# A change to a kernel

A Trainium2 kernel in raw Bass for eight cores. Each change is traced through the code before it is run; then its result is given, and at the end why.

## The inputs

From the reference program:

~~~python
D_MODEL = 4096
BATCH = 1
SEQ = 256
DEPTH = 2
CHUNK = 64
N_META = 16
EPS = 1e-6
NEG_INF = -1e30
A_HEADS = 32
A_KV_HEADS = 4
HEAD_DIM = 64
A_WIDTH = A_HEADS * HEAD_DIM
KV_WIDTH = A_KV_HEADS * HEAD_DIM
WINDOW = 128
WINDOW_CHUNKS = WINDOW // CHUNK
POOL_WINDOWS = (2, 4, 8, 16)
B_GROUPS = len(POOL_WINDOWS)
B_WIDTH = D_MODEL - A_WIDTH
B_GROUP_WIDTH = B_WIDTH // B_GROUPS
C_WIDTH = D_MODEL
CONV_WIDTH = 31
REL_BUCKETS = 32
REL_MAX_DIST = 128
N_EVEN = (DEPTH + 1) // 2
N_ODD = DEPTH // 2
AB_IN = A_WIDTH + 2 * KV_WIDTH + A_WIDTH + B_WIDTH + B_WIDTH
AB_SPLITS = (A_WIDTH, A_WIDTH + KV_WIDTH, A_WIDTH + 2 * KV_WIDTH,
             2 * A_WIDTH + 2 * KV_WIDTH, 2 * A_WIDTH + 2 * KV_WIDTH + B_WIDTH)
C_IN = 3 * C_WIDTH
kernel_name = "hybrid_swa_pool_conformer_trunk"
_drawn_inputs = setup_inputs
def setup_inputs(seed: int = 0) -> dict:
    key = jax.random.key(seed)
    ks = jax.random.split(key, 20)
    f32 = jnp.float32
    nrm = lambda k, shape, s: jax.random.normal(k, shape, f32) * s
    return {
        "x": nrm(ks[0], (BATCH, SEQ, D_MODEL), 1.0),
        "meta_tokens": nrm(ks[1], (N_META, D_MODEL), 1.0),
        "norm_g": 1.0 + nrm(ks[2], (DEPTH, D_MODEL), 0.02),
        "final_norm_g": 1.0 + nrm(ks[3], (D_MODEL,), 0.02),
        "rel_bias": nrm(ks[4], (REL_BUCKETS, A_HEADS), 0.5),
        "w_in_ab": nrm(ks[5], (N_EVEN, D_MODEL, AB_IN), D_MODEL ** -0.5),
        "attn_sinks": nrm(ks[6], (N_EVEN, A_HEADS), 0.5),
        "w_pool": nrm(ks[7], (N_EVEN, B_GROUPS, B_GROUP_WIDTH, B_GROUP_WIDTH), B_GROUP_WIDTH ** -0.5),
        "pool_scale": 1.0 + nrm(ks[8], (N_EVEN, B_WIDTH), 0.05),
        "w_out_ab": nrm(ks[9], (N_EVEN, A_WIDTH + B_WIDTH, D_MODEL), (A_WIDTH + B_WIDTH) ** -0.5),
        "w_in_c": nrm(ks[10], (N_ODD, D_MODEL, C_IN), D_MODEL ** -0.5),
        "dw_w": nrm(ks[11], (N_ODD, CONV_WIDTH, C_WIDTH), CONV_WIDTH ** -0.5),
        "dw_b": nrm(ks[12], (N_ODD, C_WIDTH), 0.02),
        "ln_g": 1.0 + nrm(ks[13], (N_ODD, C_WIDTH), 0.02),
        "ln_b": nrm(ks[14], (N_ODD, C_WIDTH), 0.02),
        "w_out_c": nrm(ks[15], (N_ODD, C_WIDTH, D_MODEL), C_WIDTH ** -0.5),
    }
def setup_inputs(seed=0):
    import zlib
    import numpy as np
    out = dict(_drawn_inputs(seed))
    spreads = {}
    factors = {'norm_g': 3.877,
     'final_norm_g': 8.048,
     'attn_sinks': 64.0,
     'pool_scale': 3.112,
     'dw_b': 4.754,
     'ln_g': 38.569,
     'ln_b': 37.122}
    for name, (base, spread) in spreads.items():
        noise = np.random.default_rng([zlib.crc32(name.encode()), seed]).standard_normal(out[name].shape)
        drawn = base * np.exp(spread * noise) if base else spread * noise
        out[name] = __import__('jax').numpy.asarray(drawn.astype(out[name].dtype))
    for name, factor in factors.items():
        out[name] = (out[name] * factor).astype(out[name].dtype)
    return out
~~~

## The kernel

This version passes the check below. Parts that the changes do not touch are left out, as marked.

~~~python
from contextlib import ExitStack
import math
import numpy as np
import concourse.bass as bass
from concourse import mybir
F32 = mybir.dt.float32
ALU = mybir.AluOpType
ACT = mybir.ActivationFunctionType
AX = mybir.AxisListType
P = 128
D = 4096
KB = D // P
META, SEQ, CHUNK = 16, 256, 64
HEADS, KV, HD = 32, 4, 64
SCALE = HD ** -0.5
TAPS = 31
POOL_W = (2, 4, 8, 16)
EPS = 1e-6
NEG = -1e30
CORES = 8
WORKERS = CORES // 2
NEW = SEQ // WORKERS
HOLD = 53
TG = 32
GROUPS = 3
OWN = GROUPS * TG
LEAD = 16
BAND = 3 * CHUNK
KEYS = BAND + META
OWN_AT = BAND - OWN
HN0 = OWN_AT - LEAD
HN = LEAD + OWN
SUMS = KEYS + GROUPS + 2
ROUNDS = 2 * GROUPS
HEADS_R = 4
PAIRS = 5
MORE = 5
ROW = 2
CH = 2048
STRIP = 512
STRIPS = CH // STRIP
UNITS = {"q": (1, 32), "kv": (1, 8), "ga": (1, 32), "gb": (1, 32), "u": (1, 32), "pool": (1, 4), "out0": (2, 32),
         "vg": (4, 32), "gc": (2, 32), "out1": (2, 32)}
STAGES = (("q", 0), ("ga", 0), ("gb", 0), ("u", 0), ("out0", 0), ("out0", 1), ("gc", 0),
          ("vg", 0), ("vg", 1), ("vg", 2), ("vg", 3), ("gc", 1), ("out1", 0), ("out1", 1))
NCH = {name: n for name, (_, n) in UNITS.items()}
CHUNKS = sum(k * n for k, n in UNITS.values())
POOL_AFTER = ("out0", 0, 7)
X_PARTS = ((0, 1), (1, 3)) + tuple((4 * g, 4) for g in range(1, 8))
X_BEFORE = {0: (0,), 1: (1,), 2: (2,), **{5 * g - 3 - (5 * g - 3) % 2: (g + 1,) for g in range(2, 8)}}
KV_AFTER = {("q", 0, 4 * j + 3): j for j in range(UNITS["kv"][1])}
COLS = {}
NCOL = 0
for _n, _k in (("g0", KB), ("mask", GROUPS * KEYS), ("inv", len(POOL_W) * OWN), ("sink", 2 * HEADS_R), ("g1", KB),
               ("lng", KB), ("lnb", KB), ("dwb", KB), ("pscale", KB // 2), ("dww", KB * TAPS)):
    COLS[_n] = NCOL
    NCOL += _k
EARLY = COLS["mask"]
MATS = ("ident", "same")
def streamed():
    order = []
    for name, k in STAGES:
        for j in range(NCH[name]):
            order.append((name, k, j))
            if (name, k, j) in KV_AFTER:
                order.append(("kv", 0, KV_AFTER[name, k, j]))
            if (name, k, j) == POOL_AFTER:
                order.extend(("pool", 0, i) for i in range(NCH["pool"]))
    return order
PLACE = {chunk: c for c, chunk in enumerate(streamed())}
def place(name, k, j):
    return PLACE[name, k, j]
def end(name, k):
    return place(name, k, NCH[name] - 1) + 1
POOL_FROM = place("gb", 0, 20)
ATTENDED = place("gb", 0, 22)
def loads():
    room = [[(0, CHUNKS)] for _ in range(PAIRS)] + [
        [(end("kv", 0), CHUNKS)],
        [(end("ga", 0), CHUNKS)],
        [(ATTENDED, CHUNKS)],
        [(end("kv", 0), end("pool", 0))],
        [(end("kv", 0), POOL_FROM), (end("pool", 0), end("gc", 0))]]
    free = [0] * len(room)
    out, slot, after = [], {}, {}
    c = 0
    while c < CHUNKS:
        open_ = {p: min(max(free[p], a) for a, b in spans if c + ROW <= b)
                 for p, spans in enumerate(room) if any(c + ROW <= b for _, b in spans)}
        pair = min(open_, key=lambda p: (open_[p], p))
        pairs = (pair,)
        n = ROW * len(pairs)
        after[c] = max(open_[p] for p in pairs)
        slot.update({c + i: ROW * pairs[0] + i for i in range(n)})
        out.extend([(c, 1), (c + 1, 1)] if c in (0, CHUNKS - 2) else [(c, n)])
        c += n
        for p in pairs:
            free[p] = c
    return out, slot, after
TRANSFERS, SLOT, USED_BEFORE = loads()
LANDED = {}
_count = [0] * ROW * (PAIRS + MORE)
for _c, _n in TRANSFERS:
    _count[SLOT[_c]] += 16
    LANDED.update({_c + _i: (SLOT[_c], _count[SLOT[_c]]) for _i in range(_n)})
def build(nc, works_in, wstream, xt, cols_in, bias_in, rows_in, mats_in, gf_in, out):
    with ExitStack() as ctx:
        def sb(name, shape):
            return ctx.enter_context(nc.sbuf_tensor(name, shape, F32))
        def sem(name):
            return ctx.enter_context(nc.semaphore(name))
        raw = sb("raw", [P, ROW * PAIRS, CH])
        cols = sb("cols", [P, NCOL])
        mats = sb("mats", [P, len(MATS), P])
        ones = sb("ones", [P, P])
        own_store = sb("own", [P, KB * HN])
# ... lines 117 to 129 left out
        def carver(store, size):
            at = 0
            def carve(n, start=None):
                nonlocal at
                at = (at if start is None else start) + n
                assert at <= size
                return store[:, at - n:at]
            return carve
        work = carver(sb("work", [P, 4 * KB * OWN]), 4 * KB * OWN)
        xT = work(KB * KEYS, 0).rearrange("p (k t) -> p k t", k=KB)
        sq = work(2 * 4 * KEYS).rearrange("p (s k t) -> p s k t", s=2, k=4)
        sq_sum = work(len(X_PARTS) * KEYS).rearrange("p (g t) -> p g t", g=len(X_PARTS))
        sq_all = work(2 * P)
        hp = work(2 * 4 * 4 * OWN, 4 * 2 * STRIP).rearrange("p (i f k t) -> p i f k t", i=2, f=4, k=4)
# ... lines 144 to 149 left out
        ycT = work(KB * NEW).rearrange("p (k t) -> p k t", k=KB)
        more_w = work(ROW * CH, 4 * 2 * STRIP + 2 * CH)
        more_h = work(ROW * CH, 0)
        more_p = work(ROW * CH)
        attn = carver(sb("attn", [P, 13952]), 13952)
        half = HEADS_R * KEYS
# ... lines 156 to 172 left out
        def bias_of(r, n):
            rows, first = (bias_first, 0) if r < 4 else (bias_last, 4)
            return rows[:, HEADS_R * (r - first):HEADS_R * (r - first + n), :]
        yT = attn(KB * OWN, 0).rearrange("p (k t) -> p k t", k=KB)
        yb = attn(GROUPS * STRIP).rearrange("p (g c) -> p g c", g=GROUPS)
        more_a = attn(2 * ROW * CH)
        junk = attn(STRIP)
        part = attn(4 * NEW).rearrange("p (i t) -> p i t", i=4)
# ... lines 181 to 186 left out
        sqc = [half.rearrange("p (k t) -> p k t", k=KB // 2)
               for half in (prod_store[:, 0:KB // 2 * NEW], attn(KB // 2 * NEW, 0))]
        rooms = [(0, raw[:, :, :].rearrange("p n w -> p (n w)")), (ROW * PAIRS, more_w), (ROW * (PAIRS + 1), more_a),
                 (ROW * (PAIRS + 3), more_h), (ROW * (PAIRS + 4), more_p)]
        def block_of(c, at, n):
            first, room = [r for r in rooms if r[0] <= SLOT[c]][-1]
            i = CH * (SLOT[c] - first) + at
            return room[:, i:i + n]
        ps = ctx.enter_context(nc.psum_tensor("ps", [P, 8, STRIP], F32))
        def col(name, i=0, n=1):
            return cols[:, COLS[name] + i:COLS[name] + i + n]
        def mat(name):
            return mats[:, MATS.index(name), :]
        def blocks(name, k0, n, t):
            return col(name, k0, n).unsqueeze(2).broadcast_to([P, n, t])
        raw_full = [sem(f"raw_full{s}") for s in range(ROW * (PAIRS + MORE))]
        chunks_used = sem("chunks_used")
        x_loaded = [sem(f"x_loaded{g}") for g in range(len(X_PARTS))]
        gain_in = sem("gain_loaded")
        cols_in_s = sem("columns_loaded")
        mats_in_s = sem("matrices_loaded")
# ... lines 208 to 220 left out
        hn_ready = sem("own_normalised")
        pooled = sem("pooled")
        q_copied = sem("q_copied")
        q_turned = sem("q_turned")
        qT_ready = sem("qT_ready")
        kT_ready = sem("kT_ready")
        vT_copied = sem("values_copied")
        v_turned = sem("values_turned")
        v_ready = sem("v_ready")
        s_done = sem("scores_done")
        s_out = sem("scores_out")
        nm_ready = sem("neg_max_ready")
        sd_ready = sem("sink_diff_ready")
        exp_done = sem("exp_done")
        p_turned = sem("probs_turned")
        pt_ready = sem("probs_t_ready")
        pv_done = sem("pv_done")
        ya_out = sem("attention_out")
        gate_a = sem("gate_a_ready")
        gate_b = sem("gate_b_ready")
        ya_ready = sem("ya_ready")
        yaT_ready = sem("yaT_ready")
        d_copied = sem("pooled_u_copied")
        d_turned = sem("pooled_u_turned")
        dT_ready = sem("pooled_u_t_ready")
        yb_ready = sem("yb_ready")
        ybT_ready = sem("ybT_ready")
        h_ready = sem("h_ready")
        h_squared = sem("h_squared")
        h1T_ready = sem("h1T_ready")
        rms1_mm = sem("rms1_summed")
        rms1_out = sem("rms1_added")
        rstd1_ready = sem("rstd1_ready")
        sig_done = sem("glu_sigmoid_ready")
        u_ready = sem("glu_ready")
        uT_ready = sem("glu_t_ready")
        conv_done = sem("conv_done")
        ln_mean_mm = sem("ln_mean_summed")
        parts_added = sem("ln_parts_added")
        centred = sem("ln_centred")
        squares_added = sem("ln_squares_added")
        ln_squared = sem("ln_squared")
        ln_var_mm = sem("ln_var_summed")
        ln_scaled = sem("ln_scaled")
        ln_silu = sem("ln_silu_ready")
        gate_c = sem("gate_c_ready")
        cT_ready = sem("gate_c_t_ready")
        yc_ready = sem("yc_ready")
        h2_squared = sem("h2_squared")
        h2_gained = sem("final_gain_applied")
        rms2_mm = sem("rms2_summed")
        rstd2_ready = sem("rstd2_ready")
        out_ready = [sem(f"out_ready{n}") for n in range(2)]
        out_done = sem("out_stored")
        dve_step = sem("dve_step")
        held = sem("held")
        block = ctx.enter_context(nc.Block())
        @block.sync
        def _(sp):
            with sp.If(sp.value_load(works_in, min_val=0, max_val=1) == 1):
                for c, n in TRANSFERS:
                    for part_ in X_BEFORE.get(c, ()):
                        k0, kn = X_PARTS[part_]
                        sp.dma_start(xT[:, k0:k0 + kn, :], xt[:, k0:k0 + kn, :]).then_inc(x_loaded[part_], 16)
                    if USED_BEFORE.get(c):
                        if SLOT[c] // ROW in (PAIRS, PAIRS + 3, PAIRS + 4):
                            sp.wait_ge(hn_ready, 4)
                        if SLOT[c] // ROW == PAIRS + 1:
                            sp.wait_ge(s_out, 4)
                        if SLOT[c] // ROW == PAIRS + 2:
                            sp.wait_ge(yaT_ready, GROUPS)
                        sp.wait_ge(chunks_used, USED_BEFORE[c])
                    sp.dma_start(block_of(c, 0, n * CH), wstream[:, c:c + n, :].rearrange("p n w -> p (n w)"))\
                        .then_inc(raw_full[SLOT[c]], 16)
                for g in range(2):
                    sp.wait_ge(out_ready[0], g + 1)
                    sp.dma_start(out[:, 0, g, :], o[:, 0, g, :]).then_inc(out_done, 16)
                sp.wait_ge(out_done, 64)
        @block.gpsimd
        def _(pool):
            with pool.If(pool.value_load(works_in, min_val=0, max_val=1) == 1):
                nc.gpsimd.memset(ones[:, :], 1.0).then_inc(ones_set, 1)
                nc.gpsimd.memset(sq_all[:, KEYS:], 1.0).then_inc(ones_set, 1)
                pool.wait_ge(bias_in_s, 32)
                pool.wait_ge(cols_in_s, 16)
                for g in range(GROUPS):
                    rows = bias_of(2 * g, 2)
                    nc.gpsimd.tensor_tensor(rows, rows,
                                            col("mask", KEYS * g, KEYS).unsqueeze(1).broadcast_to([P, 8, KEYS]),
                                            ALU.add).then_inc(bias_ready, 1)
        @block.tensor
        def _(pe):
            with pe.If(pe.value_load(works_in, min_val=0, max_val=1) == 1):
                def landed(c):
                    slot, count = LANDED[c]
                    pe.wait_ge(raw_full[slot], count)
                def unit(name, k, bank, stationary, groups, free=(), late=(), hooks=(), ready=(), onto=None):
                    hooks, ready = dict(hooks), dict(ready)
                    for j in range(NCH[name]):
                        for task in hooks.get(j, ()):
                            task()
                        if j == 0:
                            for s, n in free:
                                pe.wait_ge(s, n)
                            if onto is not None:
                                for i, g in enumerate(groups):
                                    nc.tensor.matmul(ps[:, bank + i, :], mat("ident"), onto(g), start=True, stop=False)
                        if j in ready:
                            pe.wait_ge(*ready[j])
                        c = place(name, k, j)
                        landed(c)
                        for i, g in enumerate(groups):
                            if j == 0 and i in late:
                                pe.wait_ge(*late[i])
                            for s in range(STRIPS):
                                mm = nc.tensor.matmul(ps[TG * s:TG * s + TG, bank + i, :], stationary(j, s, g),
                                                      block_of(c, STRIP * s, STRIP),
                                                      start=j == 0 and onto is None, stop=j == NCH[name] - 1)
                        mm.then_inc(chunks_used, 1)
                def own_x(kb, s, g):
                    return xT[:, kb, OWN_AT + TG * g:OWN_AT + TG * g + TG]
                def own(kb, s, g):
                    return hown[:, kb, LEAD + TG * g:LEAD + TG * g + TG]
                def input_sums():
                    pe.wait_ge(ones_set, 2)
                    pe.wait_ge(sq_total, 1)
                    nc.tensor.matmul(ps[:, 3, 0:KEYS], ones[:, :], sq_all[:, 0:KEYS], start=True, stop=True)
                    for g in range(GROUPS):
                        for s in range(STRIPS):
                            at = OWN_AT + TG * g
                            nc.tensor.matmul(ps[TG * s:TG * s + TG, 3, KEYS + g:KEYS + g + 1], sq_all[:, at:at + TG],
                                             ones[:, 0:1], start=True, stop=True)
                    for i in range(2):
# ... lines 354 to 357 left out
                def keys_values(j):
                    def task():
                        c = place("kv", 0, j)
                        landed(c)
                        for kb in range(4 * j, 4 * j + 4):
                            for b, bank in enumerate((6, 7, 4, 5)):
                                mm = nc.tensor.matmul(ps[:, bank, 0:KEYS], block_of(c, STRIP * (kb % 4) + P * b, P),
                                                      xT[:, kb, :], start=kb == 0, stop=kb == KB - 1)
                        mm.then_inc(chunks_used, 1)
                    return task
                def values_turn():
                    pe.wait_ge(vT_copied, 2)
                    pe.wait_ge(qT_ready, 2)
                    for b in range(2):
                        nc.tensor.transpose(ps[:, 7, P * b:P * b + P], vT[:, b, 0:P], mat("ident"))
                        tr = nc.tensor.transpose(ps[0:KEYS - P, 7, KV * HD + P * b:KV * HD + P * b + P],
                                                 vT[:, b, P:KEYS], mat("ident"))
                    tr.then_inc(v_turned, 1)
                def turn(bank, src, done, *waits):
                    def task():
                        for s, n in waits:
                            pe.wait_ge(s, n)
                        for b in range(4):
                            tr = nc.tensor.transpose(ps[:, bank, P * b:P * b + P], src[:, P * b:P * b + P],
                                                     mat("ident"))
                        tr.then_inc(done, 1)
                    return task
# ... lines 385 to 400 left out
                def probs_turn(r):
                    def task():
                        pe.wait_ge(exp_done, r + 1)
                        for e in range(HEADS_R):
                            nc.tensor.transpose(ps[:, 6, P * e:P * e + P], lg[:, e, 0:P], mat("ident"))
                            tr = nc.tensor.transpose(ps[0:KEYS - P, 7, P * e:P * e + P], lg[:, e, P:KEYS],
                                                     mat("ident"))
                        tr.then_inc(p_turned, 1)
                    return task
                def weighted_values(r):
                    def task():
                        pe.wait_ge(pt_ready, r + 1)
                        for e in range(HEADS_R):
                            par, b = e // 2, e % 2
                            for s in range(STRIPS):
                                out_ = ps[TG * s:TG * s + TG, 6, HD * (2 * b + par):HD * (2 * b + par) + HD]
                                lhs = slice(P * e + TG * s, P * e + TG * s + TG)
                                kv = slice(HD * s, HD * s + HD)
                                nc.tensor.matmul(out_, pt[:, 0, lhs], v[:, 0, kv], start=True, stop=False)
                                mm = nc.tensor.matmul(out_, pt[0:KEYS - P, 1, lhs], v[0:KEYS - P, 1, kv],
                                                      start=False, stop=True)
                        mm.then_inc(pv_done, 1)
                    return task
                def pool_products():
                    pe.wait_ge(dT_ready, GROUPS)
                    for j in range(NCH["pool"]):
                        c = place("pool", 0, j)
                        landed(c)
                        for g in range(GROUPS):
                            for s in range(STRIPS):
                                mm = nc.tensor.matmul(ps[TG * s:TG * s + TG, 3 + g, :], dT[:, g, j, TG * s:TG * s + TG],
                                                      block_of(c, STRIP * s, STRIP),
                                                      start=j == 0, stop=j == NCH["pool"] - 1)
                        mm.then_inc(chunks_used, 1)
                def hidden_sums():
                    pe.wait_ge(h_squared, 2 * GROUPS)
                    for n in range(2):
                        mm = nc.tensor.matmul(ps[:, 6, 0:GROUPS], mat("same"), ssq[:, n, :], start=n == 0, stop=n == 1)
                    mm.then_inc(rms1_mm, 1)
                def token_sums(parts, bank, done, *waits):
                    def task():
                        for s, n in waits:
                            pe.wait_ge(s, n)
                        for i, src in enumerate(parts):
                            mm = nc.tensor.matmul(ps[:, bank, 0:NEW], ones[:, :], src, start=i == 0,
                                                  stop=i == len(parts) - 1)
                        mm.then_inc(done, 1)
                    return task
                every = tuple(range(GROUPS))
                unit("q", 0, 0, own_x, every, ready={k0: (xg_ready, g + 1) for g, (k0, _) in enumerate(X_PARTS)},
                     hooks={**{4 * g + 4: [keys_values(g)] for g in range(7)}, 30: [input_sums]})
                keys_values(7)()
                pe.wait_ge(mats_in_s, 16)
                unit("ga", 0, 3, own, every, free=((var_ready, 1),), late={1: (vT_copied, 1), 2: (vT_copied, 2)},
                     ready={8 * i: (hn_ready, i + 1) for i in range(4)}, hooks={
                    2: [turn(6, q[:, 0, :], q_turned, (q_copied, 1), (kT_ready, 1))],
                    3: [turn(7, q[:, 1, :], q_turned, (q_copied, 2))],
                    5: [values_turn],
                    6: [turn(6, q[:, 2, :], q_turned, (q_copied, 3), (qT_ready, 1))],
                    9: [scores(0)], 12: [probs_turn(0)], 14: [weighted_values(0)],
                    16: [scores(1)], 19: [probs_turn(1)], 21: [weighted_values(1)],
                    23: [scores(2)], 26: [probs_turn(2)], 28: [weighted_values(2)], 30: [scores(3)]})
                unit("gb", 0, 0, own, every, free=((q_copied, 3),), hooks={
                    2: [probs_turn(3)], 4: [weighted_values(3)],
                    6: [scores(4)], 9: [probs_turn(4)], 11: [weighted_values(4)],
                    13: [scores(5)], 16: [probs_turn(5)], 18: [weighted_values(5)]})
                unit("u", 0, 3, lambda kb, s, g: hp[:, kb // 4 % 2, s, kb % 4, TG * g:TG * g + TG], every,
                     free=((gate_a, 3),), ready={4 * i: (pooled, i + 1) for i in range(8)})
                unit("out0", 0, 0, lambda kb, s, g: yT[:, kb, TG * g:TG * g + TG], every, free=((gate_b, 3),),
                     ready={0: (yaT_ready, 3), 16: (ybT_ready, 3)}, hooks={
                    2: [turn(6, d[:, 0, :], d_turned, (d_copied, 1))],
                    3: [turn(7, d[:, 1, :], d_turned, (d_copied, 2))],
                    5: [turn(6, d[:, 2, :], d_turned, (d_copied, 3), (dT_ready, 1))],
                    8: [pool_products]})
                unit("out0", 1, 3, lambda kb, s, g: yT[:, kb, TG * g:TG * g + TG], every, free=((yb_ready, 3),))
                def h1(kb, s, g):
                    return h1T[:, kb, TG * g:TG * g + TG]
                unit("gc", 0, 0, h1, every[1:], free=((h_ready, 3),), ready={0: (h1T_ready, 3), 16: (h1T_ready, 6)},
                     hooks={16: [hidden_sums]})
                unit("vg", 0, 3, h1, every, free=((h_ready, 6),))
                unit("vg", 1, 0, h1, every, free=((gate_c, 2),))
                unit("vg", 2, 3, h1, every, free=((u_ready, 3),))
                unit("vg", 3, 0, h1, every, free=((u_ready, 6),))
                unit("gc", 1, 3, h1, every[1:], free=((u_ready, 9),), hooks={
                    22: [token_sums([part[:, i, :] for i in range(4)], 7, ln_mean_mm, (parts_added, 4))],
                    25: [token_sums([part[:, i, :] for i in range(2)], 6, ln_var_mm, (squares_added, 2),
                                    (rms1_out, 1))]})
                def yc(kb, s, g):
                    return ycT[:, kb, TG * (g - 1):TG * g]
                unit("out1", 0, 0, yc, every[1:], free=((u_ready, 12),), onto=lambda g: h[:, g, 0, :],
                     ready={0: (yc_ready, 1), 16: (yc_ready, 2)})
                def first_sums():
                    pe.wait_ge(h2_squared, 2)
                    pe.wait_ge(centred, 1)
                    nc.tensor.matmul(ps[:, 7, 0:2], mat("same"), ss2[:, 0, :], start=True, stop=False)
                unit("out1", 1, 3, yc, every[1:], free=((gate_c, 4),), onto=lambda g: h[:, g, 1, :],
                     hooks={6: [first_sums]})
                pe.wait_ge(h2_squared, 4)
                nc.tensor.matmul(ps[:, 7, 0:2], mat("same"), ss2[:, 1, :], start=False, stop=True).then_inc(rms2_mm, 1)
        @block.vector
        def _(dve):
            works = dve.value_load(works_in, min_val=0, max_val=1)
            with dve.If(works == 0):
                idle = raw[0:1, :, :]
                nc.vector.memset(idle, 0.0).then_inc(held, 1)
                for i in range(HOLD):
                    dve.wait_ge(held, i + 1)
                    nc.vector.tensor_tensor(idle, idle, idle, ALU.mult).then_inc(held, 1)
                dve.wait_ge(held, HOLD + 1)
            with dve.If(works == 1):
                steps = 0
                def after(ins):
                    nonlocal steps
                    steps += 1
                    ins.then_inc(dve_step, 1)
                    return steps
                def variance(src, r):
                    nc.vector.tensor_scalar(r[:, 0, :], src, 1.0 / D, EPS, ALU.mult, ALU.add).then_inc(var_ready, 1)
                def inverse_root(k, r):
                    var, t, root = r[:, 0, :], r[:, 1, :], r[:, 2, :]
                    dve.wait_ge(root_ready, k)
                    n = after(nc.vector.reciprocal(root, root))
                    dve.wait_ge(dve_step, n)
                    n = after(nc.vector.tensor_tensor(t, root, root, ALU.mult))
                    dve.wait_ge(dve_step, n)
                    n = after(nc.vector.scalar_tensor_tensor(t, t, -0.5, var, ALU.mult, ALU.mult))
                    dve.wait_ge(dve_step, n)
                    return nc.vector.scalar_tensor_tensor(root, t, 1.5, root, ALU.add, ALU.mult)
                def pool_tokens(i):
                    k0 = 4 * i
                    if i == 0:
                        dve.wait_ge(chunks_used, POOL_FROM)
                    if i >= 2:
                        dve.wait_ge(pooled, i)
                        dve.wait_ge(chunks_used, place("u", 0, k0 - 5) + 1)
                    src = hown[:, k0:k0 + 4, :]
                    a, w = src, 1
                    for f in range(4):
                        while w < POOL_W[f]:
                            b = pb if a is pa else pa
                            n = after(nc.vector.tensor_tensor(b[:, :, 2 * w - 1:], a[:, :, 2 * w - 1:],
                                                              a[:, :, w - 1:HN - w], ALU.add))
                            dve.wait_ge(dve_step, n)
                            a, w = b, 2 * w
                        inv = col("inv", OWN * f, OWN).unsqueeze(1).broadcast_to([P, 4, OWN])
                        dst = hp[:, i % 2, f, :, :]
                        n = after(nc.vector.tensor_tensor(dst, a[:, :, LEAD:], inv, ALU.mult))
                        dve.wait_ge(dve_step, n)
                        ins = nc.vector.tensor_tensor(dst, dst, src[:, :, LEAD:], ALU.subtract)
                    ins.then_inc(pooled, 1)
                def softmax_max(r):
                    def two(x):
                        return x.rearrange("p (a b) -> p a b", a=2)
                    sink = col("sink", HEADS_R * (r % 2), HEADS_R)
                    dve.wait_ge(s_done, r + 1)
                    nc.vector.scalar_tensor_tensor(
                        lg.rearrange("p (a b) k -> p a (b k)", a=2), ps[:, 6:8, 0:2 * KEYS], SCALE,
                        bias_of(r, 1).rearrange("p (a b) k -> p a (b k)", a=2),
                        ALU.mult, ALU.add).then_inc(s_out, 1)
                    dve.wait_ge(s_out, r + 1)
                    i = after(nc.vector.tensor_reduce(mx, lg, AX.X, ALU.max))
                    dve.wait_ge(dve_step, i)
                    i = after(nc.vector.tensor_tensor(mx, mx, sink, ALU.max))
                    dve.wait_ge(dve_step, i)
                    nc.vector.tensor_scalar(nm, mx, -1.0, None, ALU.mult).then_inc(nm_ready, 1)
                    dve.wait_ge(nm_ready, r + 1)
                    nc.vector.tensor_tensor(sd, nm, sink, ALU.add).then_inc(sd_ready, 1)
                def softmax_sum(r):
                    dve.wait_ge(exp_done, r + 1)
                    i = after(nc.vector.tensor_tensor(tot, sm, es, ALU.add))
                    dve.wait_ge(dve_step, i)
                    return after(nc.vector.reciprocal(rec, tot))
                def attention_out(r, i):
                    dve.wait_ge(pv_done, r + 1)
                    dve.wait_ge(dve_step, i)
                    at = 256 * (r % 2)
                    nc.vector.tensor_tensor(
                        ya[:, r // 2, at:at + 256].rearrange("p (b a c) -> p b a c", b=2, a=2),
                        ps[:, 6, 0:256].rearrange("p (b a c) -> p b a c", b=2, a=2),
                        rec.rearrange("p (a b) -> p b a", a=2).unsqueeze(3).broadcast_to([P, 2, 2, HD]),
                        ALU.mult).then_inc(ya_out, 1)
                def group(x, k0, g, n=16):
                    return x[:, k0:k0 + n, TG * g:TG * g + TG]
                def turned(dst, src):
                    return nc.vector.transpose(dst, src.rearrange("p (b c) -> p b c", c=TG))
                dve.wait_ge(gain_in, 16)
                for g, (k0, n) in enumerate(X_PARTS):
                    dve.wait_ge(sq_ready, g + 1)
                    k = slice(k0, k0 + n)
                    nc.vector.tensor_tensor(xT[:, k, :], xT[:, k, :], blocks("g0", k0, n, KEYS), ALU.mult)\
                        .then_inc(xg_ready, 1)
                    nc.vector.tensor_reduce(sq_sum[:, g, :], sq[:, g % 2, 0:n, :].rearrange("p k t -> p t k"), AX.X,
                                            ALU.add).then_inc(sq_added, 1)
                dve.wait_ge(sq_added, len(X_PARTS))
                nc.vector.tensor_reduce(sq_all[:, 0:KEYS], sq_sum.rearrange("p g t -> p t g"), AX.X, ALU.add)\
                    .then_inc(sq_total, 1)
# ... lines 597 to 600 left out
                nc.vector.tensor_copy(rcol[:, :], root0[:, 2, KEYS:SUMS]).then_inc(rstd0_ready, 1)
                dve.wait_ge(xg_ready, len(X_PARTS))
                for i in range(4):
                    nc.vector.tensor_tensor(hown[:, 8 * i:8 * i + 8, :], xT[:, 8 * i:8 * i + 8, HN0:HN0 + HN],
                                            root0[:, 2, HN0:HN0 + HN].unsqueeze(1).broadcast_to([P, 8, HN]),
                                            ALU.mult).then_inc(hn_ready, 1)
# ... lines 607 to 641 left out
                def hidden(n):
                    dve.wait_ge(chunks_used, end("out0", n))
                    for g in range(GROUPS):
                        nc.vector.tensor_tensor(h[:, g, n, :], ps[:, 3 * n + g, :], h[:, g, n, :], ALU.add)\
                            .then_inc(h_ready, 1)
                def hidden_t(n):
                    i = 0
                    for g in range(GROUPS):
                        dve.wait_ge(h_ready, GROUPS * n + g + 1)
                        i = after(turned(group(h1T, 16 * n, g), h[:, g, n, :]))
                    for g in range(GROUPS):
                        dve.wait_ge(dve_step, i - GROUPS + 1 + g)
                        nc.vector.tensor_tensor(group(h1T, 16 * n, g), group(h1T, 16 * n, g),
                                                blocks("g1", 16 * n, 16, TG), ALU.mult).then_inc(h1T_ready, 1)
# ... lines 656 to 665 left out
                def glu(i):
                    bank = 3 - 3 * (i % 2)
                    for g in range(GROUPS):
                        dve.wait_ge(sig_done, GROUPS * i + g + 1)
                        nc.vector.scalar_tensor_tensor(sg[:, g, :], ps[:, bank + g, 0:STRIP // 2], root1[:, 2, g:g + 1],
                                                       sg[:, g, :], ALU.mult, ALU.mult).then_inc(u_ready, 1)
                    if i:
                        dve.wait_ge(conv_done, i)
                    for g in range(GROUPS):
                        dve.wait_ge(u_ready, GROUPS * i + g + 1)
                        turned(group(uT, 0, g, 8), sg[:, g, :]).then_inc(uT_ready, 1)
                def by_token(x):
                    return x.rearrange("p k t -> p t k")
                def convolve(i):
                    dve.wait_ge(uT_ready, GROUPS * (i + 1))
                    for f in range(8):
                        k0 = 8 * i + f
                        first = uT[:, f, OWN - NEW - TAPS + 1:OWN]
                        windows = bass.AP(first.tensor, first.offset, [first.ap[0], (1, NEW), (1, TAPS)])
                        taps = col("dww", TAPS * k0, TAPS).unsqueeze(1)
                        step = after(nc.vector.tensor_tensor(prod, windows, taps.broadcast_to([P, NEW, TAPS]),
                                                             ALU.mult))
                        dve.wait_ge(dve_step, step)
                        step = after(nc.vector.tensor_reduce(y[:, k0, :], prod, AX.X, ALU.add))
                        dve.wait_ge(dve_step, step)
                    yn = y[:, 8 * i:8 * i + 8, :]
                    nc.vector.tensor_tensor(yn, yn, blocks("dwb", 8 * i, 8, NEW), ALU.add).then_inc(conv_done, 1)
                    dve.wait_ge(conv_done, i + 1)
                    nc.vector.tensor_reduce(part[:, i, :], by_token(yn), AX.X, ALU.add).then_inc(parts_added, 1)
                def gate_t(n):
                    for g in range(2):
                        dve.wait_ge(gate_c, 2 * n + g + 1)
                        turned(group(ycT, 16 * n, g), sgc[:, g, :]).then_inc(cT_ready, 1)
                gate_t(0)
                for i in range(4):
                    glu(i)
                    convolve(i)
                def tokens(row):
                    return row.unsqueeze(1).broadcast_to([P, KB, NEW])
                dve.wait_ge(ln_mean_mm, 1)
                i = after(nc.vector.tensor_scalar(mu[:, :], ps[:, 7, 0:NEW], 1.0 / D, None, ALU.mult))
                dve.wait_ge(dve_step, i)
                nc.vector.tensor_tensor(y, y, tokens(mu[:, :]), ALU.subtract).then_inc(centred, 1)
                for n in range(2):
                    dve.wait_ge(ln_squared, n + 1)
                    nc.vector.tensor_reduce(part[:, n, :], by_token(sqc[n]), AX.X, ALU.add)\
                        .then_inc(squares_added, 1)
                dve.wait_ge(ln_var_mm, 1)
                variance(ps[:, 6, 0:NEW], root2)
                i = after(inverse_root(3, root2))
                dve.wait_ge(dve_step, i)
                i = after(nc.vector.tensor_tensor(y, y, tokens(root2[:, 2, :]), ALU.mult))
                dve.wait_ge(dve_step, i)
                i = after(nc.vector.tensor_tensor(y, y, blocks("lng", 0, KB, NEW), ALU.mult))
                dve.wait_ge(dve_step, i)
                nc.vector.tensor_tensor(y, y, blocks("lnb", 0, KB, NEW), ALU.add).then_inc(ln_scaled, 1)
                dve.wait_ge(ln_silu, 1)
                for n in range(2):
                    if n:
                        gate_t(1)
                    dve.wait_ge(cT_ready, 2 * n + 2)
                    k = slice(16 * n, 16 * n + 16)
                    nc.vector.tensor_tensor(ycT[:, k, :], ycT[:, k, :], y[:, k, :], ALU.mult).then_inc(yc_ready, 1)
                dve.wait_ge(gf_in_s, 16)
                for n in range(2):
                    for g in range(2):
                        dve.wait_ge(h2_squared, 2 * n + g + 1)
                        nc.vector.tensor_tensor(o[:, n, g, :], ps[:, 3 * n + g, :], gf[:, n, :], ALU.mult)\
                            .then_inc(h2_gained, 1)
                dve.wait_ge(rms2_mm, 1)
                variance(ps[:, 7, 0:2], root3)
                inverse_root(4, root3).then_inc(rstd2_ready, 1)
                dve.wait_ge(rstd2_ready, 1)
                for g in range(2):
                    nc.vector.tensor_scalar(o[:, 0, g, :], o[:, 0, g, :], root3[:, 2, g:g + 1], None, ALU.mult)\
                        .then_inc(out_ready[0], 1)
        @block.scalar
        def _(act):
            with act.If(act.value_load(works_in, min_val=0, max_val=1) == 1):
                def copy(dst, src, done):
                    nc.scalar.activation(dst, src, ACT.Copy).then_inc(done, 1)
                def root(k, r):
                    act.wait_ge(var_ready, k)
                    nc.scalar.activation(r[:, 2, :], r[:, 0, :], ACT.Sqrt).then_inc(root_ready, 1)
                act.dma_start(cols[:, 0:EARLY], cols_in[:, 0:EARLY]).then_inc(gain_in, 16)
                for g, (k0, n) in enumerate(X_PARTS):
                    act.wait_ge(x_loaded[g], 16)
                    if g >= 2:
                        act.wait_ge(sq_added, g - 1)
                    nc.scalar.activation(sq[:, g % 2, 0:n, :], xT[:, k0:k0 + n, :], ACT.Square).then_inc(sq_ready, 1)
                    if g == 6:
                        act.dma_start(mats[:, :, :], mats_in).then_inc(mats_in_s, 16)
                        act.dma_start(cols[:, EARLY:], cols_in[:, EARLY:]).then_inc(cols_in_s, 16)
                        act.dma_start(bias_first, bias_in[:, 0:4 * HEADS_R, :]).then_inc(bias_in_s, 16)
                        act.dma_start(bias_last, bias_in[:, 4 * HEADS_R:, :]).then_inc(bias_in_s, 16)
                root(1, root0)
                act.wait_ge(chunks_used, end("kv", 0))
                for b in range(2):
                    copy(vT[:, b, :], ps[:, 4 + b, 0:KEYS], vT_copied)
                act.wait_ge(rstd0_ready, 1)
                for g in range(GROUPS):
                    nc.scalar.activation(q[:, g, :], ps[:, g, :], ACT.Copy, scale=rcol[:, g:g + 1]).then_inc(q_copied, 1)
                def queries_t(g, bank):
                    act.wait_ge(q_turned, g + 1)
                    copy(qT[g].rearrange("p b c -> p (b c)"), ps[:, bank, :], qT_ready)
                queries_t(0, 6)
                queries_t(1, 7)
                act.wait_ge(v_turned, 1)
                nc.scalar.activation(v[0:KEYS - P, 1, :], ps[0:KEYS - P, 7, KV * HD:], ACT.Copy,
                                     scale=rcol[0:KEYS - P, 4:5])
                nc.scalar.activation(v[:, 0, :], ps[:, 7, 0:KV * HD], ACT.Copy, scale=rcol[:, 3:4]).then_inc(v_ready, 1)
                queries_t(2, 6)
                def exps(r):
                    act.wait_ge(nm_ready, r + 1)
                    for e in range(HEADS_R):
                        nc.scalar.activation(lg[:, e, :], lg[:, e, :], ACT.Exp, bias=nm[:, e:e + 1],
                                             accum_out=sm[:, e:e + 1])
                    act.wait_ge(sd_ready, r + 1)
                    nc.scalar.activation(es, sd, ACT.Exp).then_inc(exp_done, 1)
                def probs_t(r):
                    act.wait_ge(p_turned, r + 1)
                    nc.scalar.activation(pt[0:KEYS - P, 1, :], ps[0:KEYS - P, 7, :], ACT.Copy)
                    copy(pt[:, 0, :], ps[:, 6, :], pt_ready)
                for r in range(3):
                    exps(r)
                    probs_t(r)
                act.wait_ge(chunks_used, end("ga", 0))
                for g in range(GROUPS):
                    nc.scalar.activation(sga[:, g, :], ps[:, 3 + g, :], ACT.Silu).then_inc(gate_a, 1)
                for r in range(3, ROUNDS):
                    exps(r)
                    probs_t(r)
                act.wait_ge(chunks_used, end("gb", 0))
                for g in range(GROUPS):
                    nc.scalar.activation(yb[:, g, :], ps[:, g, :], ACT.Silu).then_inc(gate_b, 1)
                act.wait_ge(chunks_used, end("u", 0))
                for g in range(GROUPS):
                    copy(d[:, g, :], ps[:, 3 + g, :], d_copied)
                for g, bank in enumerate((6, 7, 6)):
                    act.wait_ge(d_turned, g + 1)
                    copy(dT[:, g, :, :].rearrange("p b c -> p (b c)"), ps[:, bank, :], dT_ready)
                act.wait_ge(chunks_used, end("pool", 0))
                act.dma_start(h.rearrange("p g n c -> p (g n c)"), rows_in).then_inc(h_in, 16)
                act.dma_start(gf.rearrange("p n c -> p (n c)"), gf_in).then_inc(gf_in_s, 16)
# ... lines 810 to 818 left out
                def rstd1(g):
                    return root1[:, 2, g:g + 1]
                def gate(i):
                    act.wait_ge(chunks_used, end("vg", i))
                    if i:
                        act.wait_ge(uT_ready, GROUPS * i)
                    bank = 3 - 3 * (i % 2)
                    for g in range(GROUPS):
                        nc.scalar.activation(sg[:, g, :], ps[:, bank + g, STRIP // 2:], ACT.Sigmoid, scale=rstd1(g))\
                            .then_inc(sig_done, 1)
                def gate_silu(n):
                    act.wait_ge(chunks_used, end("gc", n))
                    if n:
                        act.wait_ge(cT_ready, 2 * n)
                    for g in range(2):
                        nc.scalar.activation(sgc[:, g, :], ps[:, 3 * n + g, :], ACT.Silu, scale=rstd1(g + 1))\
                            .then_inc(gate_c, 1)
# ... lines 836 to 865 left out
def buckets(rel):
    n = np.abs(rel)
    nf = np.maximum(n, 1).astype(np.float32)
    large = 8 + (np.log(nf / np.float32(8)) / np.float32(math.log(16.0)) * np.float32(8)).astype(np.int32)
    return np.where(rel > 0, 16, 0) + np.where(n < 8, n, np.minimum(large, 15))
def worker_tables(w):
    p0 = META + NEW * w - (OWN - NEW)
    keys = np.concatenate([np.arange(p0 + OWN - BAND, p0 + OWN), np.arange(META)])
    queries = np.arange(p0, p0 + OWN)
    chunk_q, chunk_k = (queries - META) // CHUNK, (keys - META) // CHUNK
    band = (keys[None] >= META) & (queries[:, None] >= META) & (chunk_k[None] <= chunk_q[:, None]) \
        & (chunk_k[None] >= chunk_q[:, None] - 1)
    seen = np.where(np.arange(KEYS)[None] >= BAND, True, band)
    mask = np.where(seen, 0.0, NEG).astype(np.float32)
    inv = np.array([1.0 / np.clip(queries + 1, 1, w_) for w_ in POOL_W], np.float32)
    return keys, queries, mask, buckets(keys[None] - queries[:, None]), inv
def kernel(**inputs):
# ... lines 883 to 886 left out
    def units(w):
        return w.reshape(KB, P, -1, CH).transpose(2, 0, 1, 3).reshape(-1, P, CH)
    turn = np.arange(D).reshape(2, STRIPS, KB // 2, TG).swapaxes(1, 2).reshape(D)
    glu = w_c[:, 0:2 * D].reshape(D, 2, 2, STRIPS, 2, STRIP // 2).transpose(0, 2, 4, 3, 1, 5).reshape(D, 2 * D)
    kv = w_ab[:, 2048:2560].reshape(8, 4, P, STRIP).transpose(0, 2, 1, 3).reshape(8, P, CH)
    pool = a["w_pool"][0].reshape(4, 4, P, STRIP).transpose(1, 2, 0, 3).reshape(4, P, CH)
    parts = {"q": units(w_ab[:, 0:2048]), "kv": kv, "ga": units(w_ab[:, 2560:4608]), "u": units(w_ab[:, 4608:6656]),
             "gb": units(w_ab[:, 6656:8704]), "pool": pool, "out0": units(a["w_out_ab"][0][turn]), "vg": units(glu[turn]),
             "gc": units(w_c[turn, 2 * D:]), "out1": units(a["w_out_c"][0][turn])}
    wstream = np.stack([parts[name][NCH[name] * k + j] for name, k, j in streamed()], 1)
    def chan(v):
        return v.reshape(-1, P).T
    def strips(v):
        return np.tile(v.reshape(GROUPS, TG, *v.shape[1:]).swapaxes(0, 1), (STRIPS,) + (1,) * v.ndim)
# ... lines 901 to 909 left out
    for core in range(CORES):
        keys, queries, mask, bucket, inv = worker_tables(core // 2)
        xt = tokens[far + keys].T.reshape(KB, P, KEYS).transpose(1, 0, 2)
        rows = tokens[far + queries].reshape(GROUPS, TG, 2, STRIPS, STRIP).transpose(3, 1, 0, 2, 4).reshape(P, -1)
        bias = a["rel_bias"][bucket][:, :, heads].reshape(GROUPS, TG, KEYS, 4, 8).transpose(3, 1, 0, 4, 2)
        cols = np.concatenate([chan(a["norm_g"][0]), strips(mask).reshape(P, -1),
                               np.broadcast_to(inv.reshape(1, -1), (P, inv.size)), sink, chan(a["norm_g"][1][turn]),
                               chan(a["ln_g"][0][turn]), chan(a["ln_b"][0][turn]), chan(a["dw_b"][0][turn]), chan(a["pool_scale"][0][turn[:D // 2]]),
                               dww], 1)
        one = {"w_stream": wstream, "x_t": xt, "cols_in": cols, "bias_in": bias.reshape(P, 2 * GROUPS * HEADS_R, KEYS),
               "rows_in": rows, "mats_in": mats, "gf_in": gf}
        in_maps.append({k: np.ascontiguousarray(v) for k, v in one.items()})
    nc = bacc.Bacc("TRN2", target_bir_lowering=False, num_devices=1)
    aps = {k: nc.dram_tensor(k, v.shape, F32, kind="ExternalInput").ap() for k, v in in_maps[0].items()}
    for core in range(CORES):
        in_maps[core]["works"] = np.array([[core % 2 == 0]], np.int32)
    out = nc.dram_tensor("out_t", (P, 2, 2, STRIP), F32, kind="ExternalOutput").ap()
    works = nc.dram_tensor("works", (1, 1), mybir.dt.int32, kind="ExternalInput").ap()
    build(nc, works, aps["w_stream"], aps["x_t"], aps["cols_in"], aps["bias_in"], aps["rows_in"], aps["mats_in"],
          aps["gf_in"], out)
    r = run_bass_kernel_spmd(nc, in_maps, core_ids=list(range(CORES)))
# ... lines 931 to 934 left out
~~~

## The check

Each version is built for the chip and then run in the instruction-level simulator with its race detector on. The run must end, and the outputs must be finite and agree with the reference within bounds. A version can fail by a data race, a semaphore race, a deadlock, NaN or inf, wrong values, a read of memory that it has not written, or a refusal by the build. The simulator fills memory that was never written with NaN and refuses most reads of bytes that still belong to an earlier tile.

## Change 1, to the kernel above

~~~diff
--- before.py
+++ after.py
@@ -20,7 +20,7 @@
 CORES = 8
 WORKERS = CORES // 2
 NEW = SEQ // WORKERS
-HOLD = 53
+HOLD = 66
 TG = 32
 GROUPS = 3
 OWN = GROUPS * TG
@@ -47,7 +47,7 @@
 CHUNKS = sum(k * n for k, n in UNITS.values())
 POOL_AFTER = ("out0", 0, 7)
 X_PARTS = ((0, 1), (1, 3)) + tuple((4 * g, 4) for g in range(1, 8))
-X_BEFORE = {0: (0,), 1: (1,), 2: (2,), **{5 * g - 3 - (5 * g - 3) % 2: (g + 1,) for g in range(2, 8)}}
+X_BEFORE = {1: (1,), 2: (2,), **{5 * g - 3 - (5 * g - 3) % 2: (g + 1,) for g in range(2, 8)}}
 KV_AFTER = {("q", 0, 4 * j + 3): j for j in range(UNITS["kv"][1])}
 COLS = {}
 NCOL = 0
@@ -277,11 +277,18 @@
         block = ctx.enter_context(nc.Block())
         @block.sync
         def _(sp):
+            def x_load(i):
+                k0, n = X_PARTS[i]
+                sp.dma_start(xT[:, k0:k0 + n, :], xt[:, k0:k0 + n, :]).then_inc(x_loaded[i], 16)
+            def load(c, n):
+                sp.dma_start(block_of(c, 0, n * CH), wstream[:, c:c + n, :].rearrange("p n w -> p (n w)"))\
+                    .then_inc(raw_full[SLOT[c]], 16)
+            x_load(0)
+            load(*TRANSFERS[0])
             with sp.If(sp.value_load(works_in, min_val=0, max_val=1) == 1):
-                for c, n in TRANSFERS:
-                    for part_ in X_BEFORE.get(c, ()):
-                        k0, kn = X_PARTS[part_]
-                        sp.dma_start(xT[:, k0:k0 + kn, :], xt[:, k0:k0 + kn, :]).then_inc(x_loaded[part_], 16)
+                for c, n in TRANSFERS[1:]:
+                    for i in X_BEFORE.get(c, ()):
+                        x_load(i)
                     if USED_BEFORE.get(c):
                         if SLOT[c] // ROW in (PAIRS, PAIRS + 3, PAIRS + 4):
                             sp.wait_ge(hn_ready, 4)
@@ -290,8 +297,7 @@
                         if SLOT[c] // ROW == PAIRS + 2:
                             sp.wait_ge(yaT_ready, GROUPS)
                         sp.wait_ge(chunks_used, USED_BEFORE[c])
-                    sp.dma_start(block_of(c, 0, n * CH), wstream[:, c:c + n, :].rearrange("p n w -> p (n w)"))\
-                        .then_inc(raw_full[SLOT[c]], 16)
+                    load(c, n)
                 for g in range(2):
                     sp.wait_ge(out_ready[0], g + 1)
                     sp.dma_start(out[:, 0, g, :], o[:, 0, g, :]).then_inc(out_done, 16)
@@ -501,7 +507,7 @@
         def _(dve):
             works = dve.value_load(works_in, min_val=0, max_val=1)
             with dve.If(works == 0):
-                idle = raw[0:1, :, :]
+                idle = raw[0:1, ROW:, :]
                 nc.vector.memset(idle, 0.0).then_inc(held, 1)
                 for i in range(HOLD):
                     dve.wait_ge(held, i + 1)
@@ -741,13 +747,13 @@
                         .then_inc(out_ready[0], 1)
         @block.scalar
         def _(act):
+            act.dma_start(cols[:, 0:EARLY], cols_in[:, 0:EARLY]).then_inc(gain_in, 16)
             with act.If(act.value_load(works_in, min_val=0, max_val=1) == 1):
                 def copy(dst, src, done):
                     nc.scalar.activation(dst, src, ACT.Copy).then_inc(done, 1)
                 def root(k, r):
                     act.wait_ge(var_ready, k)
                     nc.scalar.activation(r[:, 2, :], r[:, 0, :], ACT.Sqrt).then_inc(root_ready, 1)
-                act.dma_start(cols[:, 0:EARLY], cols_in[:, 0:EARLY]).then_inc(gain_in, 16)
                 for g, (k0, n) in enumerate(X_PARTS):
                     act.wait_ge(x_loaded[g], 16)
                     if g >= 2:
~~~

### Trace

1. The diff in order.
- `HOLD` goes from 53 to 66. It sets the trip count and the final wait on `held` on idle cores.
- `X_BEFORE` loses key 0, so part 0 of `xT` is no longer loaded from inside the loop.
- In `sync`, helpers `x_load` and `load` appear. `x_load(0)` and `load(*TRANSFERS[0])` are issued before the `If`. Buffers: `xT[:, 0:1, :]` and slot 0 of `raw`. Semaphores: `x_loaded[0]` and `raw_full[0]`.
- The loop now runs over `TRANSFERS[1:]` and uses `load(c, n)`.
- `idle` goes from `raw[0:1, :, :]` to `raw[0:1, ROW:, :]`.
- In `scalar`, the DMA of `cols[:, 0:EARLY]` with `gain_in` moves ahead of the `If`.

2. Which transfer is hoisted? In `loads()`, c = 0 has every `free` at 0. The five `PAIRS` rooms open at 0 and the others at later ends, so `min` over `(open_, p)` picks pair 0. `slot` gets {0: 0, 1: 1} and `after[0] = 0`. Because c is 0, `out.extend([(c, 1), (c + 1, 1)])` yields (0, 1) and (1, 1). The hoisted call is therefore `load(0, 1)`. `block_of(0, 0, 2048)` picks the room starting at 0 and columns 0:2048 of the flattened `raw`, which is `raw[:, 0, :]`. The source is `wstream[:, 0:1, :]`, also 2048 wide. Shapes agree.

3. Does hoisting skip a wait that the loop made? `USED_BEFORE.get(0)` is 0, which is false, so transfer 0 had no wait. For c = 0 the old loop issued part 0 and then chunk 0; the new code issues the same two in the same order. Nothing on a working core uses these bytes earlier: slot 0 has no former tenant, and `xT` is the first use of `work`.

4. The remaining loop, first trips. `TRANSFERS[1]` is (1, 1): `X_BEFORE[1] = (1,)` gives `xT[:, 1:4, :]`, then slot 1. Next is c = 2: part 2, then pair 1. For the generated keys, g = 2 gives 7 - 1 = 6 for part 3, g = 3 gives 12 for part 4, g = 4 gives 17 - 1 = 16 for part 5, g = 5 gives 22 for part 6, g = 6 gives 27 - 1 = 26 for part 7, and g = 7 gives 32 for part 8. With 1 and 2, parts 1 to 8 are loaded once each and part 0 is loaded outside. All keys are even or 1, matching starts in `TRANSFERS`, whose pairs begin at even c. No part is lost or doubled.

5. Semaphore counts on a working core. `LANDED[0]` is (0, 16), and the single increment of 16 on `raw_full[0]` from chunk 0 comes first. The next tenant of slot 0 adds to 32 and still passes `sp.wait_ge(chunks_used, USED_BEFORE[c])` first. Can that later increment meet the wait for 16? Chunk 0's product must have incremented `chunks_used`, so the wait for 16 is already over. `x_loaded[0]` gets 16 once, and ACT waits for 16. The last trip, (CHUNKS - 1, 1), is unchanged in bytes and semaphore.

6. Names. Inside `x_load`, `k0, n` are locals; `load` takes c and n; both close over `sp`. The loop variable `i` is passed as an argument, so nothing binds late. `xt`, `wstream`, `xT` and `raw_full` exist before the block. HBM to SBUF F32 copies from SP and ACT are the same plain kind as before, legal on HWDGE.

7. The ACT hoist. `cols[:, 0:EARLY]` is g0, width `COLS["mask"]` = 32. The reader is `blocks("g0", ...)` on DVE after `dve.wait_ge(gain_in, 16)`. There is still one increment of 16. The second DMA writes `cols[:, EARLY:]`, disjoint. No compute instruction preceded it in the old order either. Its bytes do not depend on `works_in`, and `value_load` reads DRAM that nobody writes.

8. Idle cores now execute three DMAs. Do they meet the DVE's work? The DMA writes are `xT[:, 0:1, :]` in `work`, `cols[:, 0:32]`, and `raw[:, 0, :]`, which includes partition 0. DVE touches `raw[0:1, 2:10, :]`, since `ROW` is 2. Slot 0 lies outside; with the former `raw[0:1, :, :]` partition 0 of slot 0 would have been written by both with nothing ordering them. The new slice closes exactly that. `work` and `cols` are separate tensors. Pool, PE and ACT compute sit within their `If`s and do nothing there.

9. The hold loop: `memset` takes `held` to 1. Trip i = 0 waits for 1 and raises it to 2; i = 33 waits for 34 and gives 35; i = 65 waits for 66 and gives 67. The final wait is `HOLD + 1` = 67, which is met. Every in-place product waits for its predecessor, so same-engine reads follow the full write. The data is written zero, 0·0 = 0, so no NaN arises. Both inputs start in partition 0, one quadrant, so the two-input hang condition for Vector instructions does not arise. Length: 53 × 20480 = 1,085,440 elements before, 66 × 16384 = 1,081,344 after, so the idle time is nearly kept.

10. Does an idle core end with DMAs still in flight? No instruction there waits on `x_loaded[0]`, `raw_full[0]` or `gain_in`. The Trainium skill's DMA page puts a fixed cost near 2 µs per DMA; the largest here is 1 MiB, several µs. The hold is over 16384 cycles at 0.96 GHz per trip, about 17 µs, times 66, near 1.1 ms. They land long before the end. No printed line waits on or clears these semaphores on an idle core, so no wait can be met wrongly. How the block's end treats an increment nobody waited for is not shown; this is the one leftover risk.

11. Outputs: idle cores write nothing to `out` in either version. Working cores compute from the same bytes in the same dependency order. `out_done` still expects 64 with its senders unchanged; the part of `scalar` that sends the other half is left out and untouched.

12. Weighing. Nothing found is a fault on a working core. The riskiest new access is the unconditional DMA into `raw[:, 0, :]` beside the idle DVE loop, closed by `idle = raw[0:1, ROW:, :]`. The unwaited DMAs on idle cores leave a small doubt about a race or semaphore report. The forecast is that the version passes.

Verdict before the run: it passes the check (chance of passing: 87 in 100).

### Result

The version failed with a semaphore race.

~~~text
SemaphoreRace: The program ends on core 0 but no engine of the core is ordered after these semaphore increments. Wait for each on core 0 before the program ends (a plain Pool drain also waits for Pool's own DMAs):
  semaphore $100 raw_full0: SP (I-53) (incremented it to 16)
  semaphore $121 x_loaded0: SP (I-52) (incremented it to 16)
  semaphore $130 gain_loaded: Activation (I-7464) (incremented it to 16)
~~~

## Trying a fix

Step 10 left this open: on an idle core `raw_full0` (SP I-53), `x_loaded0` (SP I-52) and `gain_loaded` (Activation I-7464) each reach 16 from a hoisted DMA, and every waiter sits in a working arm. The idle arm must wait for all three; DVE already runs there.

~~~diff
--- before.py
+++ after.py
@@ -514,4 +514,7 @@
                     nc.vector.tensor_tensor(idle, idle, idle, ALU.mult).then_inc(held, 1)
                 dve.wait_ge(held, HOLD + 1)
+                dve.wait_ge(x_loaded[0], 16)
+                dve.wait_ge(raw_full[0], 16)
+                dve.wait_ge(gain_in, 16)
             with dve.If(works == 1):
                 steps = 0
~~~

On an idle core each of the three semaphores gets one increment of 16, so the waits are met and DVE is ordered after all three before the program ends. Working cores skip that arm and keep their waits in PE, ACT and DVE. No buffer or count changes, and `raw[0:1, ROW:, :]` stays clear of slot 0. The remaining risk is a second fault that the end-of-program report hid; it looks small. Chance of passing: 93 in 100.

The patched version passed the check.

The pass confirms that waits in the `works == 0` arm alone clear the message, so the failing path was the idle one, although `in_maps` gives core 0 a `works` of 1. The patch cures the fault: DVE is ordered after all three increments. The hoists and the narrower `idle` slice stay, and nothing is given up. The three waits were tested together, and the patched version was not run on a chip.

## Why change 1 failed

The deciding rule comes from the message: some engine of the core must be ordered after each DMA's increment before the program ends. A wait does this, and for Pool's own DMAs a plain Pool drain does too. Before the change the branch itself protected these lines, since DMA and waiter stood in arms with the same condition.

On a chip, harm is unclear. By the Trainium skill's DMA page the transfers cost microseconds, and the hold lasts about 1.1 ms, so they would very likely have landed. Elapsed time is no guarantee, though, and what an increment that came after the end would do was not tested.

The trace in hindsight. Step 10 went wrong. It reached the exact place, then answered with duration: "They land long before the end." A time estimate orders nothing for a race detector. The step also looked for a wait that could be met wrongly; a DMA's increment that no engine is ordered after when the program ends is a semaphore race too. The old code shows the discipline: SP ends its arm with `sp.wait_ge(out_done, 64)`, although no work follows that wait. Listing each hoisted `then_inc` against the waits of the `works == 0` arm shows three unmatched; the patched version matches them.

Step 12 kept this as "a small doubt" and still forecast a pass. The counts in step 9 hold, 1,085,440 against 1,081,344 elements, and so does the disjointness in step 8.

To carry over. When a DMA is moved out of a conditional arm, check every path that now runs it for a wait on its completion semaphore before the program ends (for Pool's own DMAs a plain Pool drain also serves); a long delay on that path does not replace the wait.
